# A change to a kernel

A Trainium2 kernel in raw Bass. Each change is traced through the code before it is run; then its result is given, and at the end why.

## The inputs

From the reference program:

~~~python
D_MODEL = 1024
BATCH = 1
SEQ = 256
DEPTH = 1
EPS = 1e-6
GRID_W = 64
D_MIX = D_MODEL
GLA_HEADS = 4
GLA_DK = 64
GLA_DV = 128
GLA_KEY_WIDTH = GLA_HEADS * GLA_DK
GLA_WIDTH = GLA_HEADS * GLA_DV
GLA_GATE_RANK = 16
GLA_GATE_NORM = 16.0
GLA_CHUNK = 64
ATT_HEADS = 8
ATT_KV_HEADS = 2
ATT_HEAD_DIM = 64
ATT_WIDTH = ATT_HEADS * ATT_HEAD_DIM
ATT_KV_WIDTH = ATT_KV_HEADS * ATT_HEAD_DIM
Q_BLOCK = 128
ROPE_THETA = 10000.0
N_GROUPS = 8
EXPERTS_PER_GROUP = 8
N_EXPERTS = N_GROUPS * EXPERTS_PER_GROUP
TOP_K = 2
D_EXPERT = 512
MOE_BLOCK = 128
IN_SIZES = (GLA_KEY_WIDTH, GLA_KEY_WIDTH, GLA_WIDTH, GLA_WIDTH,
            GLA_GATE_RANK, GLA_GATE_RANK,
            ATT_WIDTH, ATT_KV_WIDTH, ATT_KV_WIDTH)
D_IN = 2336
N_MEM = 256
NORM_EPS = 1e-6
NEG_INF = -1e30
MIX_WIDTH = D_MODEL
MOBA_WIDTH = MIX_WIDTH // 2
RET_WIDTH = MIX_WIDTH - MOBA_WIDTH
MOBA_HEAD_DIM = 64
MOBA_HEADS = MOBA_WIDTH // MOBA_HEAD_DIM
MOBA_BLOCK = 256
MOBA_TOPK = 3
MOBA_Q_BLOCK = 32
def setup_inputs(seed=0):
    out = dict(first_inputs(seed))
    for name, value in second_inputs(seed + 1).items():
        if name != "x":
            out[name + "_2"] = value
    return out
def setup_inputs(seed=0):
    import zlib
    import numpy as np
    out = dict(_drawn_inputs(seed))
    spreads = {}
    factors = {'gla_up_fwd_bias': 2.936,
     'gla_out_gain': 3.78,
     'q_norm_gain': 2.859,
     'k_norm_gain': 2.768,
     'b_group': 4.863,
     'b_expert': 5.897,
     'att_out_gain': 4.025,
     'norm2_gain': 2.816}
    for name, (base, spread) in spreads.items():
        noise = np.random.default_rng([zlib.crc32(name.encode()), seed]).standard_normal(out[name].shape)
        drawn = base * np.exp(spread * noise) if base else spread * noise
        out[name] = __import__('jax').numpy.asarray(drawn.astype(out[name].dtype))
    for name, factor in factors.items():
        out[name] = (out[name] * factor).astype(out[name].dtype)
    return out
~~~

## The kernel

This version passes the check below. Parts that the changes do not touch are left out, as marked.

~~~python
from contextlib import ExitStack
import numpy as np
import concourse.bass as bass
from concourse import mybir
F32 = mybir.dt.float32
I32 = mybir.dt.int32
ALU = mybir.AluOpType
ACT = mybir.ActivationFunctionType
AX = mybir.AxisListType
P = 128
SEQ, D = 256, 1024
TT = SEQ // P
KD = D // P
EPS = 1e-6
GLA_H, GLA_DK, GLA_DV, GLA_CHUNK, GLA_RANK = 4, 64, 128, 64, 16
GATE_NORM = 16.0
GQA_H, GQA_KV, HD = 8, 2, 64
NG, EPG, NE, F_EXP = 8, 8, 64, 512
# ... lines 19 to 38 left out
RING, SLOT = 6, 4096
TOK = 32
BATCH = 4
NB = NE // BATCH
MAX_ROUNDS = SEQ // TOK
NEG = -1e30
IN_UNITS = [(C, min(512, D_IN - C)) for C in (1536, 2048, 0, 512, 1024)]
SCRATCH = 5
OUT_G = (6, 7)
# ... lines 48 to 54 stand in the diff
    i = np.arange(P)
    s, t = i[:, None], i[None, :]
    same = (s // GLA_CHUNK) == (t // GLA_CHUNK)
    half = GLA_CHUNK // 2
# ... lines 59 to 62 left out
    cols = {
# ... lines 64 to 68 left out
        "slot": np.tile(np.arange(TOK), (P, 1)),
        "rounds": np.tile(TOK * np.arange(1, MAX_ROUNDS), (P, 1)),
# ... lines 71 to 84 left out
    at, n = {}, 0
    for name, a in cols.items():
        at[name] = (n, n + a.shape[1])
        n += a.shape[1]
    c1 = np.concatenate([np.asarray(a, f) for a in cols.values()], 1)
# ... lines 90 to 111 left out
def build(nc, t_in, consts, out):
    c1_at, c2_at = consts["c1_at"], consts["c2_at"]
    with ExitStack() as ctx:
        def sb(name, cols, dt=F32):
            return ctx.enter_context(nc.sbuf_tensor(name, [P, cols], dt))
        sems, counted = {}, {}
        STAGE_COUNTS = {("n1", "Tv"): 3, ("pm", "tp"): 4, ("n2", "tp"): 3, ("n2", "Ta"): 3, ("n2", "Tv"): 1}
        for signal, stages in (
                ("ss", "n1 mm att n2 fin pm om+pc oc+pf of"),
                ("rstd", "n1 mm gqa att n2 fin pm ret om+pc oc+pf of"),
                ("n", "mix mix2 pc pf"),
                ("tp", "n1 mm mix n2 pm mix2 pc pf"),
                ("Ta", "n1 mm mix n2 pm mix2 pc cmix pf"),
# ... lines 125 to 134 left out
        for signal, counts in (("mm", (10, 4, IN2_MM[6], 4, 9, 9)), ("ev0", (5, 2, IN2_EV[0][6], 2, 3, 3)),
                               ("ev1", (5, 2, IN2_EV[1][6], 2, 6, 6))):
# ... lines 137 to 141 left out
        for signal in ("sc", "nm", "exp", "scaled", "ptp", "PT", "pv"):
            for stage, base in (("gqa", 0), ("moba", 8), ("cross", 14)):
                counted[f"{stage}_{signal}"] = ("attention_" + signal, base, 1)
        for signal, name in (("gs_mm", "sc"), ("gs_tp", "ptp"), ("gs_act", "exp"), ("gs_dve", "PT")):
            counted[signal] = ("attention_" + name, 22, 1)
        for signal, base in (("gu_mm", 0), ("down_mm", 2 * GU_FIRST), ("down_fin", 2 * GU_FIRST + 4)):
            counted[signal] = ("ffn_mm", base, 1)
        for signal, name, base in (("w1_second", "late_in0", 0), ("w1_third", "late_in1", 0),
                                   ("w2_in3", "late_in0", 16), ("w2_in4", "late_in1", 16)):
# ... lines 151 to 180 left out
        for signal in ("moe_g", "moe_gu", "moe_d", "moe_sel"):
            counted[signal] = (signal, 1, 1)
        def S(name):
            name = counted.get(name, (name,))[0]
            if name not in sems:
                sems[name] = ctx.enter_context(nc.semaphore(name))
            return sems[name]
        def at(name, value):
            _, base, stride = counted.get(name, (name, 0, 1))
            return S(name), base + stride * value
        ring = sb("ring", RING * SLOT)
        x = sb("x", TT * D).rearrange("p (t d) -> p t d", t=TT)
        xn = sb("xn", TT * D).rearrange("p (t d) -> p t d", t=TT)
        xT_ = sb("xT", KD * SEQ)
        xT = xT_.rearrange("p (k s) -> p k s", k=KD)
        mix_ = sb("mix", TT * D)
        mix = mix_.rearrange("p (t d) -> p t d", t=TT)
        big = sb("big", 6144)
        aux = sb("aux", 8192)
        c1 = sb("c1", consts["c1"].shape[1])
        c2 = sb("c2", KD * SEQ)
# ... lines 202 to 208 stand in the diff
        def C1(name, lo=0, hi=None):
# ... lines 210 to 214 left out
        ident = C1("ident")
        bank = [ctx.enter_context(nc.psum_tensor(f"bank{i}", [P, 512], F32)) for i in range(8)]
        def kv_of(i4, ch):
            c = 2 * ((ch if i4 < 2 else 3 - ch) // 2) + i4 % 2
# ... lines 219 to 224 stand in the diff
        decay_exp = aux[:, 1024:3072].rearrange("p (i t w c) -> p i t w c", i=4, t=TT, w=2)
# ... lines 226 to 253 left out
        def cut(n):
            cut_at[0] += n
            return big[:, cut_at[0] - n:cut_at[0]]
# ... lines 257 to 268 left out
        picked = cut(2 * NE).rearrange("p (t e) -> p t e", t=TT)
        gate_of = cut(2 * NE).rearrange("p (t e) -> p t e", t=TT)
        place = cut(TT * (NE + BATCH)).rearrange("p (t e) -> p t e", t=TT)
        slots_now = cut(TOK)
        rounds_f = cut(8)
# ... lines 274 to 280 stand in the diff
        ck_rows = big[:, cut_at[0]:cut_at[0] + 2 * D]
        assert cut_at[0] + 2 * D <= 6144
        proj2 = big[:, :].rearrange("p (t c) -> p t c", t=TT)
        xn_flat = xn[:, :, :].rearrange("p t d -> p (t d)")
# ... lines 285 to 288 left out
        CV_COLS = CK_COLS = D // NB
# ... lines 290 to 292 left out
        moe_v = aux[:, 0:2 * D].rearrange("p (t d) -> p t d", t=TT)
        moe_k = aux[:, 6144:8192].rearrange("p (t d) -> p t d", t=TT)
        first_round = gla_gain
        kept_v, kept_k = C1("before"), C1("lower")
# ... lines 297 to 386 left out
        def down_parts(n):
# ... lines 388 to 390 left out
            rows = [down_S[n][:, P * h * i:P * h * (i + 1)].rearrange("p (k s) -> p k s", k=h) for i in range(4)]
# ... lines 392 to 403 left out
        def _(sp):
# ... lines 405 to 407 left out
            for g, (c, n) in enumerate(IN_UNITS):
                src = chunks(t_in["w_in"][0])[:, :, c:c + n]
                dst = slot(g)[:, 0:KD * n].rearrange("p (k c) -> p k c", k=KD)
                if g == 0:
                    for k, signal in enumerate(FIRST_QUARTERS):
                        sp.dma_start(dst[:, 2 * k:2 * k + 2, :], src[:, 2 * k:2 * k + 2, :]).then_inc(S(signal), 16)
# ... lines 414 to 417 left out
            for g in range(RING, PRE_UNITS):
                sp.wait_ge(*at(*slot_read[g - RING]))
# ... lines 420 to 429 stand in the diff
                sp.wait_ge(*at("out_gla", 1))
                sp.dma_start(dst[:, 0:h], w[:, 0:h]).then_inc(S("moe_head"), 16)
                sp.wait_ge(*at("out_mm", TT + 2))
                sp.dma_start(dst[:, h:], w[:, h:]).then_inc(S(f"moe_in{RING - 1}"), 16)
            def last_load(expert):
                w = t_in["w_down"][0, expert].rearrange("e (p k) c -> p (e k) c", p=P)
                dst, h = slot(PRE_UNITS + 2 * RING - 1).rearrange("p (k c) -> p k c", k=4), D // 2
                sp.dma_start(dst[:, :, 0:h], w[:, :, 0:h]).then_inc(S(f"moe_in{RING - 1}"), 16)
# ... lines 438 to 447 stand in the diff
            for u in range(RING):
                if u == RING - 1:
                    split_load(bass.ds(MOE_UNITS[u][1], 1))
                    break
                if PRE_UNITS + u - RING == SCRATCH:
                    sp.wait_ge(*at("gla_o", TT))
# ... lines 454 to 460 stand in the diff
                    sp.wait_ge(*at("rest_mm", 2))
                    sp.wait_ge(*at("gqa_qk", 1))
                    resident(c1[:, dead:dead + D], 7, 1, 0, "ckw_in")
                if PRE_UNITS + u - RING == SCRATCH:
                    sp.wait_ge(*at("mix_n", TT))
                    resident(aux[:, 0:4 * D], 0, 4, D, "cvw_in")
                    resident(aux[:, 7168:8192], 1, 1, 0, "ckw_in")
                    resident(aux[:, 4096:6144], 2, 2, 0, "ckw_in")
                    resident(ck_rows, 4, 2, 0, "ckw_in")
                    sp.wait_ge(*at("out_mm", TT))
                    resident(mix_[:, :], 6, 2, D, "cvw_in")
# ... lines 472 to 493 stand in the diff
                else:
                    last_load(experts_of(NB - 1, u))
            sp.wait_ge(*at("rounds_ready", 1))
# ... lines 497 to 503 stand in the diff
                        else:
                            last_load(experts_of(b, u))
# ... lines 506 to 512 stand in the diff
                if isinstance(src, tuple):
                    for w in range(2):
# ... lines 515 to 524 left out
        def _(pool):
            def load(dst, src, name):
                pool.dma_start(dst, src).then_inc(S(name), 16)
# ... lines 528 to 552 left out
            pool.wait_ge(*at("w1_in0", 16))
            for t in range(TT):
# ... lines 555 to 561 stand in the diff
                pool.tensor_scalar(mem[:, t, :], mem[:, t, :], stat[:, 36 + t:37 + t], None, ALU.mult
                                   ).then_inc(S("mm_n"), 1)
            rstd("gqa", 2 * (GQA_H + GQA_KV), HD, 16, 1)
            pool.wait_ge(*at("mm_tp", TT))
            load(row_gain[:, 1, :], t_in["final_gain"].rearrange("(o d) -> o d", o=1).to_broadcast([P, D]), "finalgain_in")
# ... lines 567 to 578 left out
            pool.tensor_tensor(r8[4], r8[1], rs[5].unsqueeze(2).to_broadcast([P, TT, EPG]), ALU.mult).then_inc(S("pool_chain"), 1)
            pool_chain[0] += 1
            pool.wait_ge(*at("pool_chain", pool_chain[0]))
            pool.tensor_tensor(gate_of.rearrange("p t (g e) -> p t g e", g=NG), rg[2].unsqueeze(3).to_broadcast([P, TT, NG, EPG]),
                               r8[4].unsqueeze(2).to_broadcast([P, TT, NG, EPG]), ALU.mult).then_inc(S("gates"), 1)
# ... lines 584 to 617 left out
        def _(pe):
# ... lines 619 to 909 left out
            def gla_out(t):
# ... lines 911 to 913 left out
                for r in range(2):
# ... lines 915 to 921 left out
                    for di, ch in parts:
                        cc = 64 * (ch % 2)
                        n = ch - 1 if di == 0 else 2 - ch
                        for odd in range(2):
                            o = 64 * odd
                            i = pe.matmul(bank[6 + odd][cc:cc + 64, r * P:(r + 1) * P],
                                          decay_exp[o:o + 64, 2 * di + r, t, 1, cc:cc + 64],
                                          state[o:o + 64, 2 * di + r, n, :], start=False, stop=True,
                                          skip_group_check=True)
# ... lines 931 to 985 left out
            second_rows(1)
# ... lines 987 to 996 stand in the diff
            pe.matmul(bank[5][:, 0:NE], C1("ones"), picked[:, 0, :], start=True, stop=False)
            pe.matmul(bank[7][:, 0:NE], C1("ones"), picked[:, 0, :], start=True, stop=False)
# ... lines 999 to 1004 left out
            pe.matmul(bank[5][:, 0:NE], C1("before"), picked[:, 1, :], start=False, stop=True).then_inc(S("place_mm"), 1)
            pe.matmul(bank[7][:, 0:NE], C1("ones"), picked[:, 1, :], start=False, stop=True).then_inc(S("total_mm"), 1)
# ... lines 1007 to 1009 left out
            for half in range(2):
# ... lines 1011 to 1020 stand in the diff
            with pe.Fori(0, rounds) as c, pe.Fori(0, NB) as b:
                it = c * NB + b
# ... lines 1023 to 1043 stand in the diff
                    if q == 0:
                        pe.wait_ge(*at("cvw_in", 48))
                        pe.wait_ge(*at("moe_v_ev", it + 1))
                    if q == 2:
                        pe.wait_ge(*at("ckw_in", 96))
                    for k in range(KD):
                        i = pe.matmul(bank[4][:, c:c + n], memT[:, k, t * P:(t + 1) * P],
                                      weights[k][:, bass.ds(b * n, n)], start=(k == 0), stop=(k == KD - 1))
                def down(q):
                    arrive("down", q)
                    if q == 1:
                        pe.wait_ge(*at("moe_head", 16))
                    w = slot(PRE_UNITS + MOE_UNITS.index(("down", q))).rearrange("p (k c) -> p k c", k=4)
                    pe.wait_ge(*at("moe_hT", it * BATCH + q + 1))
                    if q >= 2:
                        pe.wait_ge(*at("moe_y_a", it * (2 * BATCH) + 2 * q - 2))
                        pe.wait_ge(*at("moe_y_v", it * (2 * BATCH) + 2 * q - 2))
                    for k in range(4):
                        for m in range(4):
                            i = pe.matmul(bank[6 + q % 2][TOK * m:TOK * (m + 1), 0:SEQ],
                                          hT[:, q % 2, TOK * k:TOK * (k + 1)], w[:, k, SEQ * m:SEQ * (m + 1)],
                                          start=(k == 0), stop=(k == 3), tile_position=(0, TOK * m))
                    i.then_inc(S("moe_d"), 1)
                def down_half(half):
                    q, w = BATCH - 1, slot(PRE_UNITS + 2 * RING - 1).rearrange("p (k c) -> p k c", k=4)
                    if half == 0:
                        arrive("down", q)
                        pe.wait_ge(*at("moe_hT", it * BATCH + q + 1))
                        pe.wait_ge(*at("moe_y_a", it * (2 * BATCH) + 2 * q - 2))
                        pe.wait_ge(*at("moe_y_v", it * (2 * BATCH) + 2 * q - 2))
                    else:
                        pe.wait_ge(*at("moe_y_a", it * (2 * BATCH) + 2 * q))
                        pe.wait_ge(*at("moe_y_v", it * (2 * BATCH) + 2 * q))
# ... lines 1077 to 1083 left out
                    i.then_inc(S("moe_d" if half else "moe_d0"), 1)
                def combine(t, half):
                    pe.wait_ge(*at("moe_y_a", it * (2 * BATCH) + 2 * BATCH - 1 + half))
                    pe.wait_ge(*at("moe_y_v", it * (2 * BATCH) + 2 * BATCH - 1 + half))
                    pe.matmul(bank[2 * t + half][:, :], sel_gateT[:, t * P:(t + 1) * P],
# ... lines 1089 to 1117 stand in the diff
                combine(1, 0)
                combine(0, 1)
# ... lines 1120 to 1133 left out
            for t in range(TT):
                for half in range(2):
                    pe.wait_ge(S("moe_xadd"), rounds * (4 * NB) + 1 + 2 * half + t)
# ... lines 1137 to 1403 left out
            def hidden(j, lo, hi):
                w = post_slot(12 + j // 2).rearrange("p (k w c) -> p k w c", k=KD, w=2)
                for gu in range(2):
                    for k in range(KD):
                        i = pe.matmul(bank[j % 4][:, gu * SEQ + lo:gu * SEQ + hi],
                                      w[:, k, gu, (j % 2) * P:(j % 2 + 1) * P],
                                      xT[:, k, lo:hi], start=(k == 0), stop=(k == KD - 1))
                if hi == SEQ:
                    i.then_inc(S("gu_mm"), 1)
# ... lines 1413 to 1421 left out
            def gate_up_products(i):
                (b11, b12, b21, b22), (t1, t2, t4) = gate_up_parts(i)
                s1, s2, s3, s4 = gs_S
                def block_product(m, left, right, first):
                    for k in range(4):
                        j = pe.matmul(gate_up_bank(i, m), left[:, k, :], right[:, k, :, :], start=(first and k == 0), stop=(k == 3),
                                      skip_group_check=not first)
# ... lines 1429 to 1495 left out
        def _(act):
# ... lines 1497 to 1509 left out
            def evac_T(name, gain=None, dst=xT, tiles=range(TT), b0=(4, 6)):
                for t in tiles:
# ... lines 1512 to 1515 left out
                    else:
                        for k in range(4):
                            i = A(dst[:, k, t * P:(t + 1) * P], src[:, k * P:(k + 1) * P], ACT.Copy,
                                  scale=col_gain[:, gain, k:k + 1])
# ... lines 1520 to 1532 left out
            for t in range(TT):
                act.wait_ge(*at("n1_tp", t + 1))
                for k in range(4):
                    i = A(xT[:, 4 + k, t * P:(t + 1) * P], bank[5 + 2 * t][:, k * P:(k + 1) * P], ACT.Copy,
                          scale=col_gain[:, 0, 4 + k:5 + k])
# ... lines 1538 to 1564 left out
            for di in range(2):
                for ch in range(2):
# ... lines 1567 to 1572 left out
                    A(key_exp[:, i4, :, :].rearrange("p i t c -> p (i t) c")[:, :, o:o + GLA_CHUNK], b[:, :, 0, :], ACT.Exp,
                      scale=-1.0 / GATE_NORM).then_inc(S("sum_exp"), 1)
            for di in range(2):
                act.wait_ge(*at("rest_mm", di + 1))
                A(key_rest[:, di, :, :].rearrange("p t c -> p (t c)"), bank[6 + di][:, :], ACT.Exp,
                  scale=1.0 / GATE_NORM).then_inc(S("rest_exp"), 1)
# ... lines 1579 to 1582 left out
            for r in range(2):
                A(gqa_qT[:, 2 * r:2 * r + 2, :].rearrange("p r s -> p (r s)"), bank[2 + r][:, :], ACT.Copy,
                  scale=HD ** -0.5).then_inc(S("gqa_T"), 1)
# ... lines 1586 to 1625 left out
            def second_evac(half):
                act.wait_ge(*at("n2_tp", 2 + half))
                for k in range(4):
                    i = A(xT[:, 4 * half + k, P:2 * P], bank[6 + half][:, k * P:(k + 1) * P], ACT.Copy,
                          scale=col_gain[:, 5, 4 * half + k:4 * half + k + 1])
                i.then_inc(S("n2_Ta"), 1)
            for t in range(TT):
# ... lines 1633 to 1635 left out
                square("n2", x, 4, xn, t)
                if t == 0:
                    evac_T("n2", 5, tiles=(0,))
# ... lines 1639 to 1659 stand in the diff
            with act.Fori(0, rounds) as c, act.Fori(0, NB) as b:
                it = c * NB + b
# ... lines 1662 to 1698 stand in the diff
                    i = A(xT[:, k, t * P:(t + 1) * P], bank[4 + 2 * t][:, k * P:(k + 1) * P], ACT.Copy,
                          scale=col_gain[:, 1, k:k + 1])
                i.then_inc(S("pm_Ta"), 1)
            for t in range(TT):
                act.wait_ge(S("moe_xadd"), rounds * (4 * NB) + 3 + t)
                square("fin", x, 6, mix, t)
            def evac_even(name, n, dst_of, bank_of, scale=1.0):
                for u in range(n):
                    act.wait_ge(*at(f"{name}_mm", 2 * u + 1))
                    A(dst_of(u), bank_of(u), ACT.Copy, scale=scale).then_inc(S(f"{name}_ev0"), 1)
# ... lines 1709 to 1711 left out
            def in2_first(u):
# ... lines 1713 to 1716 left out
                A(proj2[:, 1, c:c + SEQ], in2_bank[u][0][:, 0:SEQ], ACT.Copy, scale=r[1]).then_inc(S("in2_ev0"), 1)
            def in2_second(u):
                c, r = IN2_UNITS[u], [in2_scale[:, t:t + 1] for t in range(TT)]
                act.wait_ge(*at("in2_mm", IN2_MM[u] + 3))
                A(proj2[:, 0, c:c + SEQ], in2_bank[u][0][:, 0:SEQ], ACT.Copy, scale=r[0]).then_inc(S("in2_ev0"), 1)
            def in2_evac(u):
# ... lines 1723 to 1725 left out
                A(proj2[:, 0, IN2_UNITS[u]:IN2_UNITS[u] + 512], bank[0][:, :], ACT.Copy, scale=in2_scale[:, 0:1]).then_inc(S("in2_ev0"), 1)
# ... lines 1727 to 1745 left out
            for r in range(2):
                act.wait_ge(*at("m_tp", r + 1))
                A(two_chunks(m_qT, r), bank[2 + r][:, :], ACT.Copy, scale=HD ** -0.5).then_inc(S("m_T"), 1)
# ... lines 1749 to 1763 left out
            def gate(t):
# ... lines 1765 to 1776 left out
            def y_half(name, t):
                for u in range(2):
                    act.wait_ge(*at(f"{name}_mm", 2 * u + t + 1 if name == "down" else 2 * t + u + 1))
# ... lines 1780 to 1873 left out
        def _(dve):
# ... lines 1875 to 2103 left out
            V.memset(stat[:, 120:121], 0.0).then_inc(S("moe_xadd"), 4)
            V.memset(stat[:, 122:123], 0.0).then_inc(S("moe_g"), 1)
            V.memset(stat[:, 125:126], 0.0).then_inc(S("moe_gu"), 1)
            V.memset(stat[:, 123:124], 0.0).then_inc(S("moe_d"), 1)
            V.memset(stat[:, 124:125], 0.0).then_inc(S("moe_v_ev"), 1)
            V.memset(stat[:, 126:127], 0.0).then_inc(S("moe_half"), 16 * (NB - 1))
            V.memset(first_round, 2.0)
            V.tensor_scalar(slots_now, C1("slot"), -float(TOK), None, ALU.add).then_inc(S("moe_round"), 1)
# ... lines 2112 to 2115 left out
            def pick(t, between=None):
# ... lines 2117 to 2137 left out
                V.scalar_tensor_tensor(picked[:, t, :].rearrange("p (g e) -> p g e", g=NG),
                                       r8[3][:, t, :].unsqueeze(1).to_broadcast([P, NG, EPG]), 1.5,
                                       group.unsqueeze(2).to_broadcast([P, NG, EPG]), ALU.is_lt, ALU.mult).then_inc(S("picked"), 1)
# ... lines 2141 to 2159 left out
            link(V.tensor_reduce(rs[2][0:1, 0:1], bank[7][0:1, 0:NE], AX.X, ALU.max))
            link(V.tensor_scalar(rounds_f[0:1, 0:7], C1("rounds")[0:1, :], rs[2][0:1, 0:1], 1.0, ALU.is_lt, ALU.add,
                                 accum_out=rounds_f[0:1, 7:8]))
            V.tensor_copy(rounds_i[0:1, 0:1], rounds_f[0:1, 7:8]).then_inc(S("rounds_ready"), 1)
            V.tensor_tensor(rg[0], lg, over(rs[0], NG), ALU.subtract).then_inc(S("route_d"), 1)
# ... lines 2165 to 2174 stand in the diff
            dve.wait_ge(*at("route_e", 2))
# ... lines 2176 to 2178 left out
            V.reciprocal(rs[5], rs[5]).then_inc(S("gate_sum"), 1)
# ... lines 2180 to 2187 stand in the diff
                dve.wait_ge(*at("moe_round", c + 2))
                V.tensor_scalar(first_round, first_round, -1.0, 0.0, ALU.add, ALU.max)
                with dve.Fori(0, NB) as b:
# ... lines 2191 to 2198 left out
                    i.then_inc(S("moe_selg"), 1)
                    dve.wait_ge(*at("moe_xg_mm", it * 2 + 2))
                    dve.wait_ge(*at("moe_selg", it + 1))
                    select(bass.ds(b * BATCH + BATCH, BATCH))
                    def last_rows(half):
                        dve.wait_ge(*at("moe_d" if half else "moe_d0", (it * BATCH + BATCH) if half else it + 1))
                        for m in (1, 3):
                            c0 = 512 * half + P * m
                            i = V.tensor_copy(y_batch[TOK * (BATCH - 1):TOK * BATCH, c0:c0 + P],
                                              bank[7 - half][TOK * m:TOK * (m + 1), 0:P])
                        i.then_inc(S("moe_y_v"), 1)
                    def add(n):
                        half, t = n // 2, n % 2
# ... lines 2212 to 2237 stand in the diff
                        add(n)
            def evac_odd(name, n, dst_of, bank_of, scale=None):
                for u in range(n):
                    dve.wait_ge(*at(f"{name}_mm", 2 * u + 2))
                    if scale is None:
# ... lines 2243 to 2248 left out
            for t in range(TT):
                dve.wait_ge(*at("pm_tp", 2 * t + 2))
                V.tensor_tensor(xT[:, 4:8, t * P:(t + 1) * P], bank[5 + 2 * t][:, :].rearrange("p (k s) -> p k s", k=4),
                                col_gain[:, 1, 4:8].unsqueeze(2).to_broadcast([P, 4, P]), ALU.mult).then_inc(S("pm_Tv"), 1)
            dve.wait_ge(*at("moe_xadd", rounds * (4 * NB) + 4))
# ... lines 2254 to 2682 left out
def kernel(**inputs):
# ... lines 2684 to 2686 left out
    arrays, t_in = {}, {}
# ... lines 2688 to 2691 left out
        t_in[name] = dram(f"in_{name}_dram", np.ascontiguousarray(inputs[name]))
    c1, c1_at, c2, c2_at, mask = shape_constants()
# ... lines 2694 to 2699 left out
~~~

## The check

Each version is built for the chip and then run in the instruction-level simulator with its race detector on. The run must end, and the outputs must be finite and agree with the reference within bounds. A version can fail by a data race, a semaphore race, a deadlock, NaN or inf, wrong values, a read of memory that it has not written, or a refusal by the build. The simulator fills memory that was never written with NaN and refuses most reads of bytes that still belong to an earlier tile. The race detector takes semaphore waits and drains, with what follows from them, as order. Queue order serves between TensorE's matmuls and transposes, except in the row-tile case below; on another engine it does not order a compute instruction's write after an earlier compute instruction's read, whatever the distance. It also counts as data races, when nothing orders them, two engines on one PSUM bank and 32-partition quadrant, reads included; two matmuls from different row tiles of one tiling mode into one bank and quadrant; and two Pool instructions in which different Q7 cores both read or both write the same 16 partitions, the cores being counted from each operand's start partition. A wait on an engine's compute instruction covers its earlier compute instructions. Most reads of SBUF or PSUM bytes last written under another tensor's name are refused, padding included.

## Change 1, to the kernel above

~~~diff
--- before.py
+++ after.py
@@ -48,7 +48,9 @@
 PRE_UNITS = 8
 FAR = 4096.0
 GQA_PAIRS = [(0, 2), (1, 3), (4, 6), (5, 7)]
-MOE_UNITS = [(part, q) for q in range(BATCH) for part in ("gate", "up", "down")]
+MOE_UNITS = [(part, 2 * h + r) for h in range(BATCH // 2) for part in ("gate", "up", "down") for r in range(2)]
+HALF = P // 2
+KH = 16
 assert len(MOE_UNITS) == 2 * RING
 def shape_constants():
     f = np.float32
@@ -202,7 +204,7 @@
         gla_mask = aux[:, 7680:8192].bitcast(I32)
         row_gain = sb("row_gain", 2 * D).rearrange("p (r d) -> p r d", r=2)
         col_gain = sb("col_gain", 7 * KD).rearrange("p (r k) -> p r k", r=7)
-        moe_gain = sb("moe_gain", KD)[:, :]
+        moe_gain = sb("moe_gain", KH)[:, :]
         att_col = sb("att_col", 4)[:, :]
         stat = sb("stat", 128)
         rounds_i = sb("rounds_i", 1, I32)
@@ -219,6 +221,9 @@
             return bank[6 + ch % 2][:, c * P:(c + 1) * P]
         def slot(g):
             return ring[:, (g % RING) * SLOT:(g % RING + 1) * SLOT]
+        def two_slots(u):
+            g = (PRE_UNITS + u) % RING
+            return ring[:, g * SLOT:(g + 2) * SLOT]
         proj = big[:, 0:TT * D_IN].rearrange("p (t c) -> p t c", t=TT)
         smallw = aux[:, 0:1024]
         la = aux[:, 0:1024].rearrange("p (t c) -> p t c", t=TT)
@@ -274,7 +279,7 @@
         sel = cut(2 * P).rearrange("p (t s) -> p t s", t=TT)
         sel_gate = cut(2 * P).rearrange("p (t s) -> p t s", t=TT)
         sel_gateT = cut(2 * P)
-        xg = cut(KD * P).rearrange("p (k s) -> p k s", k=KD)
+        xg = cut(KH * HALF).rearrange("p (k s) -> p k s", k=KH)
         eg = cut(2 * P).rearrange("p (i c) -> p i c", i=2)
         hx = cut(2 * P).rearrange("p (i j f) -> p i j f", i=2, j=4)
         hT = cut(2 * P).rearrange("p (i c) -> p i c", i=2)
@@ -420,10 +425,22 @@
                 u = OUT_G.index(g)
                 sp.dma_start(slot(g).rearrange("p (k c) -> p k c", k=KD), chunks(t_in["w_out"][0])[:, :, 512 * u:512 * (u + 1)]
                              ).then_inc(S(f"w1_in{g % RING}"), 16)
+            def pair_rows(part, experts):
+                return t_in["w_" + part][0, experts].rearrange("e (p k) c -> (e p) (k c)", p=HALF)
+            def loads(us):
+                return [u for u in us if MOE_UNITS[u][0] == "down" or MOE_UNITS[u][1] % 2 == 0]
             def moe_load(u, expert):
                 part, _ = MOE_UNITS[u]
-                w = t_in["w_" + part][0, expert].rearrange("e (p k) c -> p (e k c)", p=P)
-                sp.dma_start(slot(PRE_UNITS + u), w).then_inc(S(f"moe_in{u % RING}"), 16)
+                if part == "down":
+                    sp.dma_start(slot(PRE_UNITS + u), t_in["w_down"][0, expert].rearrange("e (p k) c -> p (e k c)", p=P)
+                                 ).then_inc(S(f"moe_in{u % RING}"), 16)
+                else:
+                    sp.dma_start(two_slots(u), pair_rows(part, expert)).then_inc(S(f"moe_in{u % RING}"), 16)
+            def first_half_load(u):
+                part, q = MOE_UNITS[u]
+                k0 = q % 2 * SLOT
+                sp.dma_start(slot(PRE_UNITS + u), pair_rows(part, bass.ds(0, 2))[:, k0:k0 + SLOT]
+                             ).then_inc(S(f"moe_in{u - 1 if q % 2 else u + 1}"), 16)
             def split_load(expert):
                 w = t_in["w_down"][0, expert].rearrange("e (p k) c -> p (e k c)", p=P)
                 dst, h = slot(PRE_UNITS + RING - 1), SLOT // 2
@@ -438,10 +455,12 @@
                 sp.dma_start(dst[:, :, h:], w[:, :, h:]).then_inc(S("moe_half"), 16)
             def moe_slot_free(u, done):
                 part, q = MOE_UNITS[u - RING]
+                if part != "down":
+                    q += 1
                 n = done + q + 1 if u >= RING else done - BATCH + q + 1
                 sp.wait_ge(*at({"gate": "moe_g", "up": "moe_gu", "down": "moe_d"}[part], n))
             def experts_of(b, u):
-                return bass.ds(b * BATCH + MOE_UNITS[u][1], 1)
+                return bass.ds(b * BATCH + MOE_UNITS[u][1], 1 if MOE_UNITS[u][0] == "down" else 2)
             rows = chunks(t_in["w_ckv_2"][0])
             def resident(dst, k, n, c, signal):
                 sp.dma_start(dst.rearrange("p (k c) -> p k c", k=n), rows[:, k:k + n, c:c + D]).then_inc(S(signal), 16)
@@ -454,7 +473,10 @@
                     sp.wait_ge(*at("gqa_pv", len(GQA_PAIRS) * TT))
                 else:
                     sp.wait_ge(*at(*slot_read[PRE_UNITS + u - RING]))
-                moe_load(u, bass.ds(MOE_UNITS[u][1], 1))
+                if MOE_UNITS[u][0] == "down":
+                    moe_load(u, bass.ds(MOE_UNITS[u][1], 1))
+                else:
+                    first_half_load(u)
                 if u == 1:
                     sp.wait_ge(*at("mm_tp", TT))
                     resident(row_gain[:, 0, :], 6, 1, 0, "ckw_in")
@@ -472,22 +494,21 @@
             sp.wait_ge(*at("route_mm", TT))
             resident(xT_[:, :], 4, 2, D, "cvw_in")
             resident(aux[:, 6144:7168], 0, 1, 0, "ckw_in")
-            part, q = MOE_UNITS[RING]
-            w = t_in["w_" + part][0, bass.ds(q, 1)].rearrange("e (p k) c -> p (e k c)", p=P)
-            dst, h = slot(PRE_UNITS + RING), SLOT // 2
+            w, dst = pair_rows(MOE_UNITS[RING][0], bass.ds(MOE_UNITS[RING][1], 2)), two_slots(RING)
             for n in range(2):
                 sp.wait_ge(*at("moe_g0", n + 1))
-                sp.dma_start(dst[:, n * h // 2:(n + 1) * h // 2], w[:, n * h // 2:(n + 1) * h // 2]).then_inc(S("moe_next"), 16)
-            sp.wait_ge(*at("moe_g", 1))
-            sp.dma_start(dst[:, h:], w[:, h:]).then_inc(S(f"moe_in{RING % RING}"), 16)
+                sp.dma_start(dst[:, n * SLOT // 2:(n + 1) * SLOT // 2], w[:, n * SLOT // 2:(n + 1) * SLOT // 2]
+                             ).then_inc(S("moe_next"), 16)
+            sp.wait_ge(*at("moe_g", 2))
+            sp.dma_start(dst[:, SLOT:], w[:, SLOT:]).then_inc(S(f"moe_in{RING % RING}"), 16)
             with sp.Fori(0, NB - 1) as b:
-                for u in range(RING + 1, 2 * RING):
+                for u in loads(range(RING + 2, 2 * RING)):
                     moe_slot_free(u, b * BATCH)
                     moe_load(u, experts_of(b, u))
-                for u in range(RING + 1):
+                for u in loads(range(RING + 1)):
                     moe_slot_free(u, b * BATCH + BATCH)
                     moe_load(u, experts_of(b + 1, u))
-            for u in range(RING + 1, 2 * RING):
+            for u in loads(range(RING + 2, 2 * RING)):
                 moe_slot_free(u, (NB - 1) * BATCH)
                 if u < 2 * RING - 1:
                     moe_load(u, experts_of(NB - 1, u))
@@ -497,7 +518,7 @@
             rounds = sp.value_load(rounds_i[0:1, 0:1], min_val=1, max_val=MAX_ROUNDS)
             with sp.If(rounds > 1):
                 with sp.Fori(1, rounds) as c, sp.Fori(0, NB) as b:
-                    for u in range(2 * RING):
+                    for u in loads(range(2 * RING)):
                         moe_slot_free(u, c * NE + b * BATCH)
                         if u < 2 * RING - 1:
                             moe_load(u, experts_of(b, u))
@@ -506,7 +527,7 @@
             for u, (src, view, signal, value) in enumerate(post):
                 if u < POST_RING:
                     part, q = MOE_UNITS[RING + (POST_SLOTS[u] - G2) % RING]
-                    sp.wait_ge(S("moe_d" if part == "down" else "moe_gu"), rounds * NE + (q + 2 - BATCH))
+                    sp.wait_ge(S("moe_d" if part == "down" else "moe_gu"), rounds * NE + ((q if part == "down" else q | 1) + 2 - BATCH))
                 else:
                     sp.wait_ge(*at(post[u - POST_RING][2], post[u - POST_RING][3]))
                 dst = view(post_slot(u))
@@ -555,7 +576,8 @@
                 load(mem[:, t, :], mem_rows[:, t, :], f"mem_in{t}")
             load(gla_mask, consts["mask"], "mask_in")
             load(gla_gain, t_in["gla_out_gain"][0:1, :].to_broadcast([P, GLA_DV]), "glagain_in")
-            load(moe_gain, t_in["norm2_gain"][0].rearrange("(p k) -> p k", p=P), "moegain_in")
+            for r in range(2):
+                load(moe_gain[HALF * r:HALF * r + HALF, :], t_in["norm2_gain"][0].rearrange("(p k) -> p k", p=HALF), "moegain_in")
             for t in range(TT):
                 rstd_tile("mm", t, 36)
                 pool.wait_ge(*at("mm_rstd", t + 1))
@@ -987,10 +1009,14 @@
             route(1, range(0, 4))
             keep_warm(2, 2)
             route(1, range(4, KD))
+            def pair_slots(t, r):
+                return sel[:, t, :].rearrange("p (h r j) -> p r h j", h=2, r=2)[:, r]
             def first_gather(t, half):
-                for k in range(4 * half, 4 * half + 4):
-                    i = pe.matmul(bank[2 + half][:, (k % 4) * P:(k % 4 + 1) * P], xn[:, t, k * P:(k + 1) * P], sel[:, t, :],
-                                  start=(t == 0 and k % 4 == 0), stop=(t == TT - 1), skip_group_check=True)
+                for k in range(8 * half, 8 * half + 8):
+                    for r in range(2):
+                        i = pe.matmul(bank[2 + half][HALF * r:HALF * r + HALF, (k % 8) * HALF:(k % 8 + 1) * HALF],
+                                      xn[:, t, k * HALF:(k + 1) * HALF], pair_slots(t, r),
+                                      start=(t == 0 and k % 8 == 0), stop=(t == TT - 1), skip_group_check=True)
                 return i
             pe.wait_ge(*at("picked", 1))
             pe.matmul(bank[4][:, 0:NE], C1("before"), picked[:, 0, :], start=True, stop=True).then_inc(S("place_mm"), 1)
@@ -1011,10 +1037,11 @@
                 first_gather(1, half).then_inc(S("moe_xg_mm"), 1)
             def gather(it, half):
                 pe.wait_ge(*at("moe_sel", it + 1))
-                for k in range(4 * half, 4 * half + 4):
+                for k in range(8 * half, 8 * half + 8):
                     for t in range(TT):
-                        i = pe.matmul(bank[2 + half][:, (k % 4) * P:(k % 4 + 1) * P], xn[:, t, k * P:(k + 1) * P],
-                                      sel[:, t, :], start=(t == 0), stop=(t == TT - 1))
+                        for r in range(2):
+                            i = pe.matmul(bank[2 + half][HALF * r:HALF * r + HALF, (k % 8) * HALF:(k % 8 + 1) * HALF],
+                                          xn[:, t, k * HALF:(k + 1) * HALF], pair_slots(t, r), start=(t == 0), stop=(t == TT - 1))
                 i.then_inc(S("moe_xg_mm"), 1)
             pe.wait_ge(*at("rounds_ready", 1))
             rounds = pe.value_load(rounds_i[0:1, 0:1], min_val=1, max_val=MAX_ROUNDS)
@@ -1023,21 +1050,28 @@
                 def arrive(part, q):
                     u = MOE_UNITS.index((part, q))
                     pe.wait_ge(*at(f"moe_in{u % RING}", it * 32 + 16 * (u // RING + 1)))
-                def hidden(part, q, dst, signal):
-                    arrive(part, q)
-                    if MOE_UNITS[RING] == (part, q):
+                def hidden(part, h, dst, signal):
+                    arrive(part, 2 * h)
+                    if h == 0:
+                        pe.wait_ge(*at("moe_in1" if part == "gate" else "moe_in3", 16))
+                    elif part == "gate":
                         pe.wait_ge(*at("moe_next", 32))
-                    w = slot(PRE_UNITS + MOE_UNITS.index((part, q))).rearrange("p (k c) -> p k c", k=KD)
-                    for k in range(KD):
-                        if (part, q) == ("gate", 0) and k in (2, 4):
+                    w = two_slots(MOE_UNITS.index((part, 2 * h))).rearrange("p (k c) -> p k c", k=KH)
+                    pe.matmul(dst[0][:, 0:P], ident, ident, start=True, stop=True)
+                    for k in range(KH):
+                        if (part, h) == ("gate", 0) and k in (4, 8):
                             i.then_inc(S("moe_g0"), 1)
-                        if (part, q, k) == ("gate", 0, 4):
+                        if (part, h, k) == ("gate", 0, 8):
                             pe.wait_ge(*at("moe_xg_v", it + 1))
+                            pe.matmul(bank[6][:, 0:P], ident, ident, start=True, stop=True)
                         for j in range(4):
-                            i = pe.matmul(dst[TOK * j:TOK * (j + 1), 0:P], xg[:, k, TOK * q:TOK * (q + 1)],
-                                          w[:, k, j * P:(j + 1) * P], start=(k == 0), stop=(k == KD - 1),
-                                          tile_position=(0, TOK * j))
-                    i.then_inc(S(signal), 1)
+                            for r in range(2):
+                                o = HALF * r
+                                i = pe.matmul(dst[r][TOK * j:TOK * (j + 1), 0:P], xg[o:o + HALF, k, TOK * h:TOK * (h + 1)],
+                                              w[o:o + HALF, k, j * P:(j + 1) * P], start=(k == 0), stop=(k == KH - 1),
+                                              tile_position=(o, TOK * j))
+                                if (k, j) == (KH - 1, 3):
+                                    i.then_inc(S(signal), 1)
                 def memory_rows(q):
                     t, keys = q % 2, q // 2
                     weights, n, c = (ck_weights, CK_COLS, P + t * CK_COLS) if keys else (cv_weights, CV_COLS, t * CV_COLS)
@@ -1089,29 +1123,28 @@
                               y_batch[:, half * 512:(half + 1) * 512], start=True, stop=True
                               ).then_inc(S("moe_cmb"), 1)
                 pe.wait_ge(*at("moe_xg_a", it + 1))
-                for q in range(BATCH):
-                    if q < 2:
-                        pe.wait_ge(*at("moe_xadd", it * 4 + 1 + 2 * q))
-                    hidden("gate", q, bank[q % 2], "moe_g")
-                    if q == 0:
-                        pe.wait_ge(*at("moe_selg", it + 1))
-                        for t in range(TT):
-                            i = pe.transpose(bank[5][:, t * P:(t + 1) * P], sel_gate[:, t, :], ident)
-                        i.then_inc(S("moe_selT_tp"), 1)
-                        pe.wait_ge(*at("moe_selT", it + 1))
-                    if q == 2:
-                        memory_rows(2)
-                    if q == 3:
-                        pe.wait_ge(*at("moe_xadd", it * 4 + 4))
-                        gather(it + 1, 0)
-                        gather(it + 1, 1)
-                    hidden("up", q, bank[5], "moe_gu")
-                    if q < 2:
-                        memory_rows(q)
-                    if q == 2:
-                        memory_rows(3)
-                    if q < BATCH - 1:
-                        down(q)
+                pe.wait_ge(*at("moe_xadd", it * 4 + 3))
+                hidden("gate", 0, (bank[0], bank[1]), "moe_g")
+                pe.wait_ge(*at("moe_selg", it + 1))
+                for t in range(TT):
+                    i = pe.transpose(bank[5][:, t * P:(t + 1) * P], sel_gate[:, t, :], ident)
+                i.then_inc(S("moe_selT_tp"), 1)
+                pe.wait_ge(*at("moe_selT", it + 1))
+                hidden("up", 0, (bank[5], bank[7]), "moe_gu")
+                memory_rows(0)
+                memory_rows(1)
+                down(0)
+                down(1)
+                memory_rows(2)
+                memory_rows(3)
+                pe.wait_ge(*at("moe_xadd", it * 4 + 4))
+                gather(it + 1, 0)
+                gather(it + 1, 1)
+                hidden("gate", 1, (bank[0], bank[1]), "moe_g")
+                pe.wait_ge(*at("moe_y_a", it * (2 * BATCH) + 4))
+                pe.wait_ge(*at("moe_y_v", it * (2 * BATCH) + 4))
+                hidden("up", 1, (bank[5], bank[7]), "moe_gu")
+                down(2)
                 down_half(0)
                 down_half(1)
                 combine(0, 0)
@@ -1639,21 +1672,21 @@
                 else:
                     second_evac(1)
                 act.wait_ge(*at("n2_rstd", t + 1))
-                A(xn[:, t, :].rearrange("p (k q) -> p q k", k=KD), x[:, t, :].rearrange("p (q k) -> p q k", k=KD), ACT.Copy,
+                A(xn[:, t, :].rearrange("p (k q) -> p q k", k=KH), x[:, t, :].rearrange("p (q k) -> p q k", k=KH), ACT.Copy,
                   scale=stat[:, 4 + t:5 + t]).then_inc(S("n2_n"), 1)
             act.wait_ge(*at("route_d", 1))
             A(rg[1], rg[0], ACT.Exp).then_inc(S("route_e"), 1)
             act.wait_ge(*at("route_d", 2))
             A(r8[4], r8[2], ACT.Exp).then_inc(S("route_e"), 1)
-            act.wait_ge(*at("moegain_in", 16))
+            act.wait_ge(*at("moegain_in", 32))
             def gathered(it):
                 act.wait_ge(*at("moe_xg_mm", it * 2 + 1))
-                for k in range(4):
-                    i = A(xg[:, k, :], bank[2][:, k * P:(k + 1) * P], ACT.Copy, scale=moe_gain[:, k:k + 1])
+                for k in range(KD):
+                    i = A(xg[:, k, :], bank[2][:, k * HALF:(k + 1) * HALF], ACT.Copy, scale=moe_gain[:, k:k + 1])
                 i.then_inc(S("moe_xg_a"), 1)
             act.wait_ge(*at("moe_xg_mm", 2))
-            for k in range(4, KD):
-                i = A(xg[:, k, :], bank[3][:, (k - 4) * P:(k - 3) * P], ACT.Copy, scale=moe_gain[:, k:k + 1])
+            for k in range(KD, KH):
+                i = A(xg[:, k, :], bank[3][:, (k - KD) * HALF:(k - KD + 1) * HALF], ACT.Copy, scale=moe_gain[:, k:k + 1])
             i.then_inc(S("moe_xg_v"), 1)
             act.wait_ge(*at("rounds_ready", 1))
             rounds = act.value_load(rounds_i[0:1, 0:1], min_val=1, max_val=MAX_ROUNDS)
@@ -1662,37 +1695,43 @@
                 def last_rows(half):
                     act.wait_ge(*at("moe_d" if half else "moe_d0", (it * BATCH + BATCH) if half else it + 1))
                     for m in (0, 2):
+                        if (half, m) == (0, 2):
+                            act.wait_ge(*at("moe_y_v", it * (2 * BATCH) + 6))
                         c0 = 512 * half + P * m
                         i = A(y_batch[TOK * (BATCH - 1):TOK * BATCH, c0:c0 + P],
                               bank[7 - half][TOK * m:TOK * (m + 1), 0:P], ACT.Copy)
                     i.then_inc(S("moe_y_a"), 1)
                 act.wait_ge(*at("moe_selT_tp", it + 1))
                 A(sel_gateT, bank[5][:, 0:SEQ], ACT.Copy).then_inc(S("moe_selT"), 1)
-                for q in range(BATCH):
-                    rows_at = bass.ds(b * CV_COLS, CV_COLS)
-                    homes = [(moe_v[:, :, rows_at], kept_v), (moe_k[:, :, rows_at], kept_k)]
-                    homes = [(home, kept.rearrange("p (t c) -> p t c", t=TT)) for home, kept in homes]
-                    if q == 2:
-                        act.wait_ge(*at("cvw_in", 48))
-                        act.wait_ge(*at("ckw_in", 96))
-                        for home, kept in homes:
-                            A(kept, home, ACT.Copy)
+                rows_at = bass.ds(b * CV_COLS, CV_COLS)
+                homes = [(moe_v[:, :, rows_at], kept_v), (moe_k[:, :, rows_at], kept_k)]
+                homes = [(home, kept.rearrange("p (t c) -> p t c", t=TT)) for home, kept in homes]
+                def silu(q):
                     act.wait_ge(*at("moe_g", it * BATCH + q + 1))
                     A(eg[:, q % 2, :], bank[q % 2][:, 0:P], ACT.Silu).then_inc(S("moe_e"), 1)
-                    if q == BATCH - 1:
-                        act.wait_ge(*at("moe_gu", it * BATCH + BATCH))
-                        gathered(it + 1)
-                    if q == BATCH - 1:
-                        last_rows(0)
-                        for home, kept in homes:
-                            i = A(home, kept, ACT.Copy)
-                        i.then_inc(S("moe_v_ev"), 1)
-                        last_rows(1)
-                        continue
+                def rows(q):
                     act.wait_ge(*at("moe_d", it * BATCH + q + 1))
                     for m in (0, 2):
                         A(y_batch[TOK * q:TOK * (q + 1), SEQ * m:SEQ * (m + 1)],
                           bank[6 + q % 2][TOK * m:TOK * (m + 1), 0:SEQ], ACT.Copy).then_inc(S("moe_y_a"), 1)
+                silu(0)
+                silu(1)
+                rows(0)
+                rows(1)
+                act.wait_ge(*at("cvw_in", 48))
+                act.wait_ge(*at("ckw_in", 96))
+                for home, kept in homes:
+                    A(kept, home, ACT.Copy)
+                silu(2)
+                silu(3)
+                act.wait_ge(*at("moe_gu", it * BATCH + BATCH))
+                gathered(it + 1)
+                rows(2)
+                last_rows(0)
+                for home, kept in homes:
+                    i = A(home, kept, ACT.Copy)
+                i.then_inc(S("moe_v_ev"), 1)
+                last_rows(1)
             for t in range(TT):
                 act.wait_ge(*at("pm_tp", 2 * t + 1))
                 for k in range(4):
@@ -2165,10 +2204,10 @@
             V.tensor_scalar(r8[5], r8[3], 1.5, None, ALU.is_lt)
             link(V.tensor_reduce(rs[1], r8[0], AX.X, ALU.max))
             V.tensor_tensor(r8[2], r8[0], over(rs[1], EPG), ALU.subtract).then_inc(S("route_d"), 1)
-            dve.wait_ge(*at("moegain_in", 16))
+            dve.wait_ge(*at("moegain_in", 32))
             dve.wait_ge(*at("moe_xg_mm", 1))
-            V.tensor_tensor(xg[:, 0:4, :], bank[2][:, :].rearrange("p (k s) -> p k s", k=4),
-                            moe_gain[:, 0:4].unsqueeze(2).to_broadcast([P, 4, P]), ALU.mult).then_inc(S("moe_xg_a"), 1)
+            V.tensor_tensor(xg[:, 0:KD, :], bank[2][:, :].rearrange("p (k s) -> p k s", k=KD),
+                            moe_gain[:, 0:KD].unsqueeze(2).to_broadcast([P, KD, HALF]), ALU.mult).then_inc(S("moe_xg_a"), 1)
             V.tensor_scalar(place[:, :, NE:], place[:, :, 0:BATCH], -float(TOK), None, ALU.add)
             dve.wait_ge(*at("route_e", 1))
             V.tensor_reduce(rs[3], rg[1], AX.X, ALU.add)
@@ -2180,8 +2219,8 @@
             rounds = dve.value_load(rounds_i[0:1, 0:1], min_val=1, max_val=MAX_ROUNDS)
             def gathered(it):
                 dve.wait_ge(*at("moe_xg_mm", it * 2 + 2))
-                V.tensor_tensor(xg[:, 4:8, :], bank[3][:, :].rearrange("p (k s) -> p k s", k=4),
-                                moe_gain[:, 4:8].unsqueeze(2).to_broadcast([P, 4, P]), ALU.mult).then_inc(S("moe_xg_v"), 1)
+                V.tensor_tensor(xg[:, KD:KH, :], bank[3][:, :].rearrange("p (k s) -> p k s", k=KD),
+                                moe_gain[:, KD:KH].unsqueeze(2).to_broadcast([P, KD, HALF]), ALU.mult).then_inc(S("moe_xg_v"), 1)
             dve.wait_ge(*at("gates", 1))
             with dve.Fori(0, rounds) as c:
                 V.tensor_scalar(slots_now, slots_now, float(TOK), None, ALU.add).then_inc(S("moe_round"), 1)
@@ -2212,26 +2251,31 @@
                         xs = x[:, t, half * 512:(half + 1) * 512]
                         dve.wait_ge(*at("moe_cmb", it * 4 + n + 1))
                         V.tensor_tensor(xs, xs, bank[2 * t + half][:, :], ALU.add).then_inc(S("moe_xadd"), 1)
-                    for q in range(BATCH):
+                    def gated(q):
                         dve.wait_ge(*at("moe_e", it * BATCH + q + 1))
                         dve.wait_ge(*at("moe_gu", it * BATCH + q + 1))
                         V.tensor_tensor(hx[:, q % 2, :, :].rearrange("p j f -> p f j"),
                                         eg[:, q % 2, :].rearrange("p (f j) -> p f j", j=4),
-                                        bank[5][:, 0:P].rearrange("p (f j) -> p f j", j=4),
+                                        bank[5 + 2 * (q % 2)][:, 0:P].rearrange("p (f j) -> p f j", j=4),
                                         ALU.mult).then_inc(S("moe_h"), 1)
                         dve.wait_ge(*at("moe_h", it * BATCH + q + 1))
                         V.transpose(hT[:, q % 2, :], hx[:, q % 2, :, :].rearrange("p j f -> p (j f)")
                                     ).then_inc(S("moe_hT"), 1)
-                        if q == BATCH - 1:
-                            gathered(it + 1)
-                            break
+                    def rows(q):
                         dve.wait_ge(*at("moe_d", it * BATCH + q + 1))
                         for m in (1, 3):
                             V.tensor_copy(y_batch[TOK * q:TOK * (q + 1), SEQ * m:SEQ * (m + 1)],
                                           bank[6 + q % 2][TOK * m:TOK * (m + 1), 0:SEQ]).then_inc(S("moe_y_v"), 1)
-                        if q == 2:
-                            for n, kept in enumerate((kept_v, kept_k)):
-                                V.copy_predicated(kept, first_round.bitcast(I32), bank[4][:, n * P:(n + 1) * P])
+                    gated(0)
+                    gated(1)
+                    rows(0)
+                    rows(1)
+                    gated(2)
+                    gated(3)
+                    gathered(it + 1)
+                    for n, kept in enumerate((kept_v, kept_k)):
+                        V.copy_predicated(kept, first_round.bitcast(I32), bank[4][:, n * P:(n + 1) * P])
+                    rows(2)
                     last_rows(0)
                     last_rows(1)
                     for n in range(4):
~~~

### Trace

1. Hunks in order.
- `MOE_UNITS` reordered by pair; `HALF`=64, `KH`=16.
- `moe_gain` grows to 16 columns; `two_slots` spans two ring slots; `xg` becomes [P,16,64].
- SP: `pair_rows`, `loads`, `moe_load`, `first_half_load`, `moe_slot_free`, `experts_of`, the split load of unit 6, the loops and the post wait. Semaphores `moe_in*`, `moe_next`, `moe_g`, `moe_gu`, `moe_d`, `moe_g0`.
- Pool: two gain loads on `moegain_in`.
- PE: gathers in 64-column pieces (banks 2, 3); `hidden` for two experts in row tiles 0 and 64, banks (0,1) and (5,7), with identity matmuls to `dst[0]` and bank 6; new loop order.
- ACT: `xn` layout, gain wait 32, `xg` copies, reordered loop, extra `moe_y_v` wait.
- DVE: the same regrouping; `copy_predicated` moves after `gated(3)`.

2. Units are now 0,1 gate; 2,3 up; 4,5 down; 6,7 gate; 8,9 up; 10,11 down. `(8+u)%6` gives two_slots(0)=slots 2,3; (2)=4,5; (6)=2,3; (8)=4,5. Downs 4,5,10,11 sit in 0,1,0,1. No pair wraps the ring.

3. Does the data agree? `"e (p k) c -> (e p) (k c)"` puts row 16p+k of expert e on partition 64e+p at column 512k+c; the e stride (524288) is 64 times the p stride (8192), so the merge is possible. `xn` column 64k+q holds feature 16q+k. The gain is loaded as 16p+k in both halves. `pair_slots` picks slots of experts 2h+r, so `xg[64r+p, k, 32h+j]` is feature 16p+k of slot j of expert 2h+r. `hidden` contracts `xg[o:o+HALF]` with `w[o:o+HALF]` into `dst[r]`. The values match. The result layout [32j+token, f] is unchanged.

4. First loads: unit 0 (k 0..7) signals `moe_in1`, unit 1 (k 8..15) signals `moe_in0`; likewise units 2, 3 signal `moe_in3`, `moe_in2`. `hidden` waits for both. Per trip `moe_in0` gains 32: trip 0 from unit 1 and the tail of unit 6, later from units 0 and 6. `arrive` asks for it*32+16, then +32. Could unit 6's increment meet the first wait? Its last DMA follows `moe_g` 2, which comes after that wait. Closed.

5. Split load of unit 6: `moe_g0` fires on the last matmul of k=3, then of k=7; the DMAs overwrite columns 0:2048 (k 0..3) and 2048:4096 (k 4..7). The rest waits for `moe_g` 2, raised on both r at (15,3). Each part is overwritten after its read.

6. Slot release at done=4: unit 0 looks at (gate,2), q becomes 3, n=4; unit 4 looks at (down,2), n=3; unit 5 n=4; unit 6 looks at (gate,0), q becomes 1, n=6. With done=0, unit 8 needs `moe_gu` 2, unit 10 `moe_d` 1, unit 11 `moe_d` 2. The last trip, b=14, loads experts up to 63 through b+1=15. `q | 1` in the post wait covers either slot of a pair. SP order 8,10,11,0,2,4,5,6 follows PE's consumption; unit 6 of the next trip waits only for that trip's first gate, whose weights came with unit 0. No cycle there.

7. Gather bits. `first_gather` uses start at k%8==0 for each r; r=0 writes quadrants 0-1 and r=1 quadrants 2-3, so each clear comes first in its quadrants and the others overwrite where bits are clear. In `gather` t=1 accumulates before the next k's start; the intervening r is in other quadrants. The PSUM page of the Trainium skill makes clears bank × quadrant, so this holds.

8. Two row tiles in one bank? r=0 writes bank 0 or 5, r=1 bank 1 or 7; never the same bank. The identity matmul into `dst[0]` uses the full array. It is a different tiling mode and its data is replaced by the first start. A [64,32] tile at (64, 32j) agrees with operand partitions 64 and output partitions 32j, as the tensor engine page of the skill demands. K=64 operands at partition 64 are also used in `gla_out`.

9. Increments on `moe_g` come from two row tiles. Can r=1's arrive first? The tensor engine page says concurrent matmuls complete in exact program order, so count 1 means r=0. How the detector treats such a pair is the residual doubt.

10. Banks 0,1: PE waits `moe_xadd` it*4+3, where n=0 and n=2 are banks 0 and 1. At trip 0 the memset's 4 passes it. Gate 1 rewrites them after `down(0)`, `down(1)` waited `moe_hT` 1, 2, which follow `moe_e` 1, 2. Combines follow `moe_hT` 3, 4. Closed.

11. Bank 5: up 0 follows `moe_selT`; up 1 follows `moe_hT` 1. Bank 7: up 0 at trip 0 follows `rounds_ready`, after DVE's reduce of bank 7; later it follows the previous combines, which waited for y 7 and 8. `down(1)` writes bank 7 after `moe_hT` 2. Up 1 waits y_a and y_v it*8+4, which are rows(0) and rows(1). `down_half(0)` waits `moe_hT` 4. The bank 6 identity matmul: the last readers are `last_rows(1)`, covered by `combine(0, 1)` waiting for 8.

12. Banks 2,3: the gather waits `moe_xadd` it*4+4. `combine(1, 0)` overwrites bank 2 after y_a 7, and ACT's `gathered` precedes `last_rows(0)`; DVE's precedes its own too. `xg` is rewritten only after `moe_gu` 4, the last `hidden` read. Closed.

13. The moved `copy_predicated`: formerly `moe_hT` 4 covered it; now it comes after `gated(3)`. Can ACT's `A(home, kept)` run too early? ACT waits `moe_y_v` it*8+6 inside `last_rows(0)`, and 6 is raised by `rows(2)`, later than both predicated copies. ACT's `A(kept, home)` precedes silu(2), awaited by `gated(2)` as `moe_e` 3. Bank 4 is complete, since `moe_gu` 3 follows `memory_rows(3)`; its next write waits `moe_v_ev`. Closed both ways.

14. Same-engine reuse: `hx[:,0]` is rewritten in `gated(2)` after its transpose read; `rows(0)` waits `moe_d` 1, which follows `moe_hT` 1. For `hx[:,1]`, `rows(1)` does it; for the next trip, `rows(2)` and `last_rows(1)`. `eg` is rewritten by silu(2) after ACT waited `moe_d` 1. `kept` is rewritten next trip after `moe_d`, which follows PE's `moe_v_ev` wait. Closed.

15. Liveness in one trip: gate0, up0; ACT silu 0,1; DVE gated 0,1; down 0,1; rows 0,1 on both; PE memory rows, gather, gate1, up1 (y=4 available); silu 2,3; gated 2,3; gathered; down 2; rows(2); halves; combines. ACT's y_v 6 needs only DVE `rows(2)`, which needs `moe_d` 3. No cycle.

16. `moegain_in` gets two increments of 16 and both readers wait 32. Whether that name shares a counter lies in left-out lines. `sb` grows by 32 bytes per partition, small.

17. Nothing printed fails. The riskiest new access is the exchange of `kept` and `home` with the predicated copy moved late; `act.wait_ge(*at("moe_y_v", it * (2 * BATCH) + 6))` closes it. What remains is how paired row-tile increments and matmul shape checks are judged. Forecast: it passes.

Verdict before the run: it passes the check (chance of passing: 75 in 100).

### Result

The version passed the check. It also gave the right result on a Trainium2 chip.

## Why change 1 passed

A near version failed with a data race:

~~~text
RaceCondition: Single-core race (core 0)
READ(c1) without proper synchronization with prior op WRITE(c1) which is DVE instruction #203, but this READ is only synchronized with DVE instructions through #199.
Prior Instruction I-4459 : DVE CopyPredicated out=[dt.float32@c1_set+160:[[1615, 128], [1, 128]]] in=[dt.int32@gla_gain_set:[[128, 128], [1, 128]], dt.float32@bank4_set:[[512, 128], [1, 128]]] 
Current Instruction I-3653 : ACT Activation out=[dt.float32@aux_set:R[Activation_tmp_3615][[8192, 128], [1024, 2], [1, 64]]] in=[dt.float32@c1_set+160:[[1615, 128], [1, 128]], 0, 1, 0] func=ActivationFunctionType.Copy 
~~~

From that version to this one:

~~~diff
--- before.py
+++ after.py
@@ -1058,4 +1058,5 @@
                         pe.wait_ge(*at("moe_next", 32))
                     w = two_slots(MOE_UNITS.index((part, 2 * h))).rearrange("p (k c) -> p k c", k=KH)
+                    pe.matmul(dst[0][:, 0:P], ident, ident, start=True, stop=True)
                     for k in range(KH):
                         if (part, h) == ("gate", 0) and k in (4, 8):
@@ -1063,4 +1064,5 @@
                         if (part, h, k) == ("gate", 0, 8):
                             pe.wait_ge(*at("moe_xg_v", it + 1))
+                            pe.matmul(bank[6][:, 0:P], ident, ident, start=True, stop=True)
                         for j in range(4):
                             for r in range(2):
@@ -1694,4 +1696,6 @@
                     act.wait_ge(*at("moe_d" if half else "moe_d0", (it * BATCH + BATCH) if half else it + 1))
                     for m in (0, 2):
+                        if (half, m) == (0, 2):
+                            act.wait_ge(*at("moe_y_v", it * (2 * BATCH) + 6))
                         c0 = 512 * half + P * m
                         i = A(y_batch[TOK * (BATCH - 1):TOK * BATCH, c0:c0 + P],
@@ -2270,7 +2274,7 @@
                     gated(3)
                     gathered(it + 1)
-                    rows(2)
                     for n, kept in enumerate((kept_v, kept_k)):
                         V.copy_predicated(kept, first_round.bitcast(I32), bank[4][:, n * P:(n + 1) * P])
+                    rows(2)
                     last_rows(0)
                     last_rows(1)
~~~

The easiest place to break is the hand-over of `kept_v` and `kept_k`. DVE's `copy_predicated` now stands after `gated(3)`, and ACT then copies `kept` to `home`. Before change 1 it stood at `q == 2`, so the `moe_hT` wait of `down_half(0)` (`it * BATCH + q + 1` with q = 3), passed on through `moe_d0`, covered it. After the change that chain reaches DVE only through the transpose of `gated(3)`.

The near version had no further wait. Its message fits: ACT's Activation reads c1+160 and writes aux, and is synchronized with DVE only through #199. CopyPredicated, masked by `gla_gain` (`first_round`) and reading bank4, is #203. That matches `gathered(it + 1)` and the two copies of `rows(2)` standing between.

Two edits close it. `copy_predicated` moves ahead of `rows(2)`, and ACT takes `act.wait_ge(*at("moe_y_v", it * (2 * BATCH) + 6))` inside `last_rows(0)`, before `A(home, kept, ACT.Copy)`. `rows(0)`, `rows(1)` and `rows(2)` give two `moe_y_v` each, so the sixth is the last copy of `rows(2)`, after both predicated copies. The deciding rule is the stated check: a wait on an engine's compute instruction covers its earlier compute instructions. The wait alone, with the old DVE order, would not have covered #203 (not run).

The trace in hindsight. The right cause was reached. Step 13 decided it: it named the moved `copy_predicated`, asked whether `A(home, kept)` could run early, and closed it with `moe_y_v` 6 from `rows(2)`. The result settles for the checker the doubt of step 9, the paired increments on `moe_g` and `moe_gu` from two row tiles. It also settles step 16, where the counter behind `moegain_in` rested on left-out lines. The build and the simulator accepted the matmul shapes left open in step 17, and the separate chip run gave the right result.

To carry over. When a write moves later on its engine, recount which instruction each reader's wait chain really reaches, and check that the write stands before the counted increment rather than merely near it.
